# Tail of the step: DMA-accumulate low parts, the last gated pair as a Strassen-style pair, and new homes and timing for the output weights

A Trainium2 kernel in Tile, reviewed for correctness before it was run.

## The reference

~~~python
import math
import jax, jax.numpy as jnp
from jax import lax
import numpy as np
D_MODEL = 1024
BATCH = 1
SEQ = 128
DEPTH = 1
DEC_BATCH = 1
DEC_SEQ = 512
PAST_LEN = 128
GRID_W = 64
D_HYENA = 1024
N_HEADS = 16
HEAD_DIM = 64
D_ATTN = N_HEADS * HEAD_DIM
WIN_ROWS_MAX = 8
WIN_COLS = 16
FILTER_EMB = 33
FILTER_BANDS = (FILTER_EMB - 1) // 2
FILTER_HIDDEN = 64
DECAY_TARGET = 1e-2
FAST_DECAY_PCT = 0.3
SLOW_DECAY_PCT = 1.5
MIN_DECAY = math.log(DECAY_TARGET) / SLOW_DECAY_PCT
MAX_DECAY = math.log(DECAY_TARGET) / FAST_DECAY_PCT
DECAY_SHIFT = 0.05
LN_EPS = 1e-5
ALPHA = (2.0 * DEPTH) ** 0.25
BETA = (8.0 * DEPTH) ** -0.25
D_IN = 4 * D_HYENA + 4 * D_ATTN + 2 * D_MODEL
NEG_INF = -1e30
kernel_name = "hyena_natten_gated_deepnorm_step"
def layer_norm(x, g, b):
    xf = x.astype(jnp.float32)
    mu = xf.mean(-1, keepdims=True)
    var = jnp.square(xf - mu).mean(-1, keepdims=True)
    return ((xf - mu) * lax.rsqrt(var + LN_EPS)).astype(x.dtype) * g + b
def modulation(cond, w_ada, b_ada):
    mod = jax.nn.silu(cond) @ w_ada + b_ada
    return jnp.split(mod, 3, axis=-1)
def short_conv(u, w, b):
    L = u.shape[1]
    up = jnp.pad(u, ((0, 0), (1, 1), (0, 0)))
    return up[:, :L] * w[0] + up[:, 1:L + 1] * w[1] + up[:, 2:L + 2] * w[2] + b
def split_projection(h, w_in, conv_w, conv_b):
    B, L, _ = h.shape
    z = h @ w_in
    hy, g_h, qkv, g_a, m = jnp.split(
        z, [3 * D_HYENA, 4 * D_HYENA, 4 * D_HYENA + 3 * D_ATTN, 4 * D_HYENA + 4 * D_ATTN], axis=-1)
    hy = short_conv(hy, conv_w, conv_b)
    v_h, x1, x0 = jnp.split(hy, 3, axis=-1)
    q, k, v = [t.reshape(B, L, N_HEADS, HEAD_DIM) for t in jnp.split(qkv, 3, axis=-1)]
    return (v_h, x1, x0, g_h), (q, k, v, g_a), m
def hyena_filters(L, f_w1, f_b1, f_w2, f_b2, f_w3, f_freq):
    t = jnp.linspace(0.0, 1.0, L, dtype=jnp.float32)[:, None]
    bands = jnp.linspace(1e-4, FILTER_BANDS - 1, FILTER_BANDS, dtype=jnp.float32)[None]
    w = 2.0 * math.pi * jnp.arange(L, dtype=jnp.float32)[:, None] / L
    z = jnp.concatenate([t, jnp.cos(bands * w), -jnp.sin(bands * w)], axis=-1)
    hf = jnp.sin(f_freq[0] * (z @ f_w1 + f_b1))
    hf = jnp.sin(f_freq[1] * (hf @ f_w2 + f_b2))
    hf = (hf @ f_w3).astype(jnp.float32).reshape(L, 2, D_HYENA)
    deltas = jnp.linspace(MIN_DECAY, MAX_DECAY, D_HYENA, dtype=jnp.float32)
    decay = jnp.exp(-t * jnp.abs(deltas)) + DECAY_SHIFT
    hf = hf * decay[:, None, :]
    return hf[:, 0], hf[:, 1]
def hyena_long_conv(v_h, x1, x0, h_fwd, h_bwd, d_bias):
    L = v_h.shape[1]
    u = v_h * x1
    filt_full = jnp.concatenate([h_fwd, jnp.zeros_like(h_fwd[:1]), h_bwd[:0:-1]], axis=0)
    n = 2 * L
    uf = jnp.fft.rfft(u.astype(jnp.float32), n=n, axis=1)
    ff = jnp.fft.rfft(filt_full, n=n, axis=0)
    y = jnp.fft.irfft(uf * ff[None], n=n, axis=1)[:, :L].astype(u.dtype)
    return (y + u * d_bias) * x0
def context_attention(q, k, v):
    B, L, H, Dh = q.shape
    s = jnp.einsum("bqhd,bkhd->bhqk", q, k).astype(jnp.float32) * (HEAD_DIM ** -0.5)
    p = jax.nn.softmax(s, axis=-1).astype(v.dtype)
    return jnp.einsum("bhqk,bkhd->bqhd", p, v).reshape(B, L, H * Dh)
def neighbourhood_attention(q, k, v, ctx_k, ctx_v, rpb):
    B, L, H, Dh = q.shape
    rows = L // GRID_W
    kh = min(WIN_ROWS_MAX, rows)
    kw = WIN_COLS
    r = jnp.arange(rows)
    col = jnp.arange(GRID_W)
    r0 = jnp.clip(r - kh // 2, 0, rows - kh)
    c0 = jnp.clip(col - kw // 2, 0, GRID_W - kw)
    slab_rows = r0[:, None] + jnp.arange(kh)[None]
    n_slab = kh * GRID_W
    kg = k.reshape(B, rows, GRID_W, H, Dh)[:, slab_rows].reshape(B, rows, n_slab, H, Dh)
    vg = v.reshape(B, rows, GRID_W, H, Dh)[:, slab_rows].reshape(B, rows, n_slab, H, Dh)
    qg = q.reshape(B, rows, GRID_W, H, Dh)
    scale = HEAD_DIM ** -0.5
    s_win = jnp.einsum("brqhd,brkhd->bhrqk", qg, kg).astype(jnp.float32) * scale
    key_row = jnp.broadcast_to(slab_rows[:, :, None], (rows, kh, GRID_W)).reshape(rows, n_slab)
    key_col = jnp.tile(col, kh)
    dr = key_row[:, None, :] - r[:, None, None]
    dc = key_col[None, None, :] - col[None, :, None]
    in_win = (key_col[None, :] >= c0[:, None]) & (key_col[None, :] < c0[:, None] + kw)
    bias = rpb[:, dr + WIN_ROWS_MAX - 1, jnp.clip(dc + WIN_COLS - 1, 0, 2 * WIN_COLS - 2)]
    s_win = jnp.where(in_win[None, None, None], s_win + bias[None].astype(jnp.float32), NEG_INF)
    s_ctx = jnp.einsum("brqhd,bkhd->bhrqk", qg, ctx_k).astype(jnp.float32) * scale
    p = jax.nn.softmax(jnp.concatenate([s_win, s_ctx], axis=-1), axis=-1).astype(v.dtype)
    o = (jnp.einsum("bhrqk,brkhd->brqhd", p[..., :n_slab], vg)
         + jnp.einsum("bhrqk,bkhd->brqhd", p[..., n_slab:], ctx_v))
    return o.reshape(B, L, H * Dh)
def merge_branches(y_h, g_h, y_a, g_a, m, w_bh, w_ba, w_out):
    p_h = (y_h * jax.nn.silu(g_h)) @ w_bh
    p_a = (y_a * jax.nn.silu(g_a)) @ w_ba
    m_h, m_a = jnp.split(jax.nn.sigmoid(m), 2, axis=-1)
    return (m_h * p_h + m_a * p_a) @ w_out
def layer_forward(x, cond, ctx_kv, p):
    shift, scale, gate = modulation(cond, p["w_ada"], p["b_ada"])
    h = x * (1 + scale) + shift
    (v_h, x1, x0, g_h), (q, k, v, g_a), m = split_projection(h, p["w_in"], p["conv_w"], p["conv_b"])
    h_fwd, h_bwd = hyena_filters(x.shape[1], p["filt_w1"], p["filt_b1"], p["filt_w2"],
                                 p["filt_b2"], p["filt_w3"], p["filt_freq"])
    y_h = hyena_long_conv(v_h, x1, x0, h_fwd, h_bwd, p["hyena_d"])
    if ctx_kv is None:
        y_a = context_attention(q, k, v)
        kv_out = (k, v)
    else:
        y_a = neighbourhood_attention(q, k, v, ctx_kv[0], ctx_kv[1], p["rpb"])
        kv_out = None
    out = merge_branches(y_h, g_h, y_a.reshape(g_a.shape), g_a, m, p["w_bh"], p["w_ba"], p["w_out"])
    x_new = layer_norm(ALPHA * x + gate * out, p["ln_g"], p["ln_b"])
    return x_new, kv_out
def setup_inputs(seed: int = 0) -> dict:
    key = jax.random.key(seed)
    ks = jax.random.split(key, 24)
    def nrm(k, shape, s):
        return jax.random.normal(k, shape, jnp.float32) * s
    return {
        "x_prompt": nrm(ks[0], (BATCH, SEQ, D_MODEL), 1.0),
        "x_sample": nrm(ks[1], (DEC_BATCH, DEC_SEQ, D_MODEL), 1.0),
        "c": nrm(ks[2], (DEC_BATCH, D_MODEL), 1.0),
        "cache_k": nrm(ks[3], (DEC_BATCH, DEPTH, PAST_LEN, N_HEADS, HEAD_DIM), 1.0),
        "cache_v": nrm(ks[4], (DEC_BATCH, DEPTH, PAST_LEN, N_HEADS, HEAD_DIM), 1.0),
        "c_ctx": nrm(ks[5], (D_MODEL,), 1.0),
        "w_ada": nrm(ks[6], (DEPTH, D_MODEL, 3 * D_MODEL), 0.5 * D_MODEL ** -0.5),
        "b_ada": nrm(ks[7], (DEPTH, 3 * D_MODEL), 0.02),
        "w_in": nrm(ks[8], (DEPTH, D_MODEL, D_IN), D_MODEL ** -0.5),
        "conv_w": nrm(ks[9], (DEPTH, 3, 3 * D_HYENA), 0.5),
        "conv_b": nrm(ks[10], (DEPTH, 3 * D_HYENA), 0.02),
        "filt_w1": nrm(ks[11], (DEPTH, FILTER_EMB, FILTER_HIDDEN), FILTER_EMB ** -0.5),
        "filt_b1": nrm(ks[12], (DEPTH, FILTER_HIDDEN), 0.1),
        "filt_w2": nrm(ks[13], (DEPTH, FILTER_HIDDEN, FILTER_HIDDEN), FILTER_HIDDEN ** -0.5),
        "filt_b2": nrm(ks[14], (DEPTH, FILTER_HIDDEN), 0.1),
        "filt_w3": nrm(ks[15], (DEPTH, FILTER_HIDDEN, 2 * D_HYENA), 0.1 * FILTER_HIDDEN ** -0.5),
        "filt_freq": 1.0 + nrm(ks[16], (DEPTH, 2, FILTER_HIDDEN), 0.1),
        "hyena_d": nrm(ks[17], (DEPTH, D_HYENA), 0.5),
        "rpb": nrm(ks[18], (DEPTH, N_HEADS, 2 * WIN_ROWS_MAX - 1, 2 * WIN_COLS - 1), 0.1),
        "w_bh": nrm(ks[19], (DEPTH, D_HYENA, D_MODEL), BETA * D_HYENA ** -0.5),
        "w_ba": nrm(ks[20], (DEPTH, D_ATTN, D_MODEL), BETA * D_ATTN ** -0.5),
        "w_out": nrm(ks[21], (DEPTH, D_MODEL, D_MODEL), BETA * D_MODEL ** -0.5),
        "ln_g": 1.0 + nrm(ks[22], (DEPTH, D_MODEL), 0.01),
        "ln_b": nrm(ks[23], (DEPTH, D_MODEL), 0.01),
    }
def reference(x_prompt, x_sample, c, cache_k, cache_v, c_ctx, w_ada, b_ada, w_in, conv_w, conv_b,
              filt_w1, filt_b1, filt_w2, filt_b2, filt_w3, filt_freq, hyena_d, rpb,
              w_bh, w_ba, w_out, ln_g, ln_b):
    xp = x_prompt
    xs = x_sample
    cond_lat = c[:, None, :]
    new_k = []
    new_v = []
    for l in range(DEPTH):
        p = {
            "w_ada": w_ada[l], "b_ada": b_ada[l], "w_in": w_in[l],
            "conv_w": conv_w[l], "conv_b": conv_b[l],
            "filt_w1": filt_w1[l], "filt_b1": filt_b1[l], "filt_w2": filt_w2[l],
            "filt_b2": filt_b2[l], "filt_w3": filt_w3[l], "filt_freq": filt_freq[l],
            "hyena_d": hyena_d[l], "rpb": rpb[l],
            "w_bh": w_bh[l], "w_ba": w_ba[l], "w_out": w_out[l],
            "ln_g": ln_g[l], "ln_b": ln_b[l],
        }
        xp, (k_ctx, v_ctx) = layer_forward(xp, c_ctx, None, p)
        new_k.append(k_ctx)
        new_v.append(v_ctx)
        xs, _ = layer_forward(xs, cond_lat, (cache_k[:, l], cache_v[:, l]), p)
    return (xp, xs, jnp.stack(new_k, axis=1), jnp.stack(new_v, axis=1))
_drawn_inputs = setup_inputs
def setup_inputs(seed=0):
    import zlib
    import numpy as np
    out = dict(_drawn_inputs(seed))
    spreads = {}
    factors = {'c': 2.863,
     'cache_k': 8.0,
     'cache_v': 8.0,
     'conv_w': 3.017,
     'conv_b': 8.0,
     'filt_w1': 4.364,
     'filt_b1': 8.0,
     'filt_w2': 4.569,
     'filt_b2': 8.0,
     'filt_w3': 4.2,
     'filt_freq': 8.0,
     'hyena_d': 4.01,
     'rpb': 8.0,
     'w_bh': 3.058,
     'w_ba': 4.928,
     'w_out': 2.879,
     'ln_g': 5.65,
     'ln_b': 5.817}
    for name, (base, spread) in spreads.items():
        noise = np.random.default_rng([zlib.crc32(name.encode()), seed]).standard_normal(out[name].shape)
        drawn = base * np.exp(spread * noise) if base else spread * noise
        out[name] = __import__('jax').numpy.asarray(drawn.astype(out[name].dtype))
    for name, factor in factors.items():
        out[name] = (out[name] * factor).astype(out[name].dtype)
    return out
~~~

## The kernel before

This version passed the check below.

Parts that the change does not touch are left out, as marked.

~~~python
import math
from contextlib import ExitStack
import numpy as np
import concourse.bass as bass
import concourse.tile as tile
from concourse import mybir
from concourse._compat import with_exitstack
F32 = mybir.dt.float32
F32R = mybir.dt.float32r
AF = mybir.ActivationFunctionType
ALU = mybir.AluOpType
PSUM = bass.MemoryType.PSUM
D = 1024
LP = 128
LS = 512
NK = 8
NT = 640
HALF = 320
PC = 0
SC = 128
B7, B01 = slice(128, 192), slice(192, 320)
GAP = SC + 1
NG = LP + 1 + LS
ALPHA = 2.0 ** 0.25
LN_EPS = 1e-5
DECAY0 = float(np.float32(1.0) + np.float32(0.05))
BIG = 1e30
T_Q, T_K, T_V, T_GA, T_MH, T_MA, T_BH, T_BA, T_WO = 32, 40, 48, 56, 64, 72, 80, 88, 96
PACKS = (
# ... lines 30 to 33 left out
KP = slice(768, 896)
KWIN = ((0, 320), (64, 448), (320, 704), (448, 768))
TWIN = ((0, 320), (320, 704), (320, 704), (704, 1024))
@with_exitstack
def tile_hyena_natten_step(ctx: ExitStack, tc: tile.TileContext, a, o):
    nc = tc.nc
    P = 128
# ... lines 41 to 53 left out
    def weave(main, side, n_main, n_side, late=0):
# ... lines 55 to 61 left out
        for _ in side:
            pass
    def now(gen):
        while True:
            try:
# ... lines 67 to 70 left out
    const = left.enter_context(tc.tile_pool(name="const", bufs=1))
    wp = left.enter_context(tc.tile_pool(name="wp", bufs=2))
    yhp = left.enter_context(tc.tile_pool(name="yhp", bufs=1))
    hp = right.enter_context(tc.tile_pool(name="hp", bufs=1, side="right"))
    ps_mm = ctx.enter_context(tc.tile_pool(name="ps_mm", bufs=4, space=PSUM))
    ps_ax = ctx.enter_context(tc.tile_pool(name="ps_ax", bufs=4, space=PSUM))
    def aux(name):
        return ps_ax.tile([P, 512], F32, tag="aux", name=name)
    def acc(name):
        return ps_mm.tile([P, 512], F32, tag="mm", name=name)
    def split(dst_h, dst_l, src, eng=None):
        hi = nc.scalar.activation(dst_h, src, AF.Copy)
        return hi, (eng or nc.vector).tensor_tensor(dst_l, src, f(dst_h), op=ALU.subtract)
    def row(pool, tag, name, dt=F32, bufs=NK + 1):
        return pool.tile([P, NT], dt, tag=tag, bufs=bufs, name=name)
    out = {"yh": {}}
    dram = ctx.enter_context(tc.tile_pool(name="dram", bufs=1, space=bass.MemoryType.DRAM))
    yh_d, ya_d, mh_d, ma_d = (dram.tile([NK, P, NT], F32, tag=t, name=t) for t in ("yh_d", "ya_d", "mh_d", "ma_d"))
    def load_pack(i):
        pack = const.tile([P, sum(n for _, n in PACKS[i])], F32, tag=f"pack{i}", name=f"pack{i}")
# ... lines 91 to 95 left out
    v_d = dram.tile([4, P, 1280], F32, tag="v_d", name="v_d")
    load_pack(0)
    cc, sel = out["cc"], out["sel"]
    bss = const.tile([P, 2, NK], F32, tag="bss", name="bss")
    hH = hp.tile([P, NK, NT], F32R, tag="hH", name="hH")
    hL = hp.tile([P, NK, NT], F32R, tag="hL", name="hL")
    st = const.tile([P, NK, 32], F32, tag="st", name="st")
    early, raws, banks = {}, {}, {}
    def wraw(i):
        raws[i] = wp.tile([P, 1024], F32, tag="raw", bufs=3, name=f"raw{i}")
        load_to(raws[i][:], a["wall"][i])
    def wtile(i, eng=None, dst=None, width=P):
# ... lines 108 to 111 left out
        if dst is None:
            wh = wp.tile([P, 1024], F32R, tag="wh", name=f"wh{i}")
            wl = wp.tile([P, 1024], F32R, tag="wl", bufs=3, name=f"wl{i}")
# ... lines 115 to 131 left out
    def accumulate(ps, w, k, xh, xl, lead=(0, 1, 2)):
        passes = (w[0], xh), (w[0], xl), (w[1], xh)
        for i in lead:
            wt, x = passes[i]
            for hf in range(2):
# ... lines 137 to 139 left out
                )
    def proj(i, xh=None, xl=None, eng=None, dst=None, low_last=False):
        if i in banks:
            return banks.pop(i)
# ... lines 144 to 162 left out
    hyc = hy.enter_context(tc.tile_pool(name="hyc", bufs=1, side="right"))
    hid = hyc.tile([P, 640], F32R, tag="hid", name="hid")
    hw = hy.enter_context(tc.tile_pool(name="hw", bufs=1, side="right"))
    hwa_stack = ctx.enter_context(ExitStack())
    hwa = hwa_stack.enter_context(tc.tile_pool(name="hwa", bufs=1))
    def temp(tag, name, bufs=1):
        return hw.tile([P, NT], F32, tag=tag, bufs=bufs, name=name)
    blocks = hw.tile([P, 12, 256], F32, tag="E", name="E")[:].rearrange("p a b -> p (a b)")
# ... lines 171 to 173 left out
    MAGIC = 12582912.0
# ... lines 175 to 212 left out
    def prologue():
# ... lines 214 to 227 left out
        SPAN = {0: (0, 128), 1: (128, 256), 2: (256, 512), 3: (512, 1024)}
        parts = {}
        def begin(i):
            if i == 1:
                parts[i] = [[row(yhp, "yh", f"w1{t}{c}", dt)[:, :512] for c in range(2)] for t, dt in (("r", F32), ("h", F32R), ("l", F32R))]
            else:
                parts[i] = [
                    [t[:, 512 * c : 512 * c + 512] for c in range(2)] for t in (
                        wp.tile([P, 1024], F32, tag="raw", bufs=3, name=f"raw{i}"), wp.tile([P, 1024], F32R, tag="wh", name=f"wh{i}"),
                        wp.tile([P, 1024], F32R, tag="wl", bufs=3, name=f"wl{i}"),
# ... lines 238 to 255 left out
        th0 = const.tile([P, 2 * NK], F32, tag="th0", name="th0")
        spare = const.tile([P, 1], F32, tag="spare", name="spare")
# ... lines 258 to 265 left out
        for k in range(NK):
            psa = aux(f"adaT{k}")
            pool, tag = ((hw, "X"), (hyc, "dftL"), (hw, "F"))[k % 3]
            wt = pool.tile([P, 2048], F32, tag=tag, name=f"ada{k}")
# ... lines 270 to 272 left out
            row_ = hwa.tile([P, 2 * P], F32, tag="fb", bufs=3, name=f"row{k}")
# ... lines 274 to 293 left out
            if k == 7:
                out["dft"] = hw.tile([P, 2560], F32, tag="F", name="draw")
# ... lines 296 to 306 left out
            mod = const.tile([P, 2, 2], F32, tag="mod", bufs=4, name=f"mod{k}")
# ... lines 308 to 311 left out
            hx = hwa.tile([P, NT], F32, tag="cv", bufs=2, name=f"hx{k}")
# ... lines 313 to 329 left out
            elif k == 7:
                w9 = hw.tile([P, 2, 1024], F32R, tag="X", name="w9")
# ... lines 332 to 338 left out
    dftH = hyc.tile([P, 2, 5, 2, P], F32R, tag="dftH", name="dftH")
    dftL = hyc.tile([P, 2, 5, 2, P], F32R, tag="dftL", name="dftL")
    gsH = hyc.tile([P, 2, P], F32R, tag="gsH", name="gsH")
    gsL = hyc.tile([P, 2, P], F32R, tag="gsL", name="gsL")
# ... lines 343 to 364 left out
    def load_decay(q, cls):
        pre[q, cls] = hwa.tile([P, 256], F32, tag="dec", bufs=2, name=f"dec{q}_{cls}")
        load_to(pre[q, cls][:], a["decay"][:, q, cls])
    def load_filter(q):
        pre[q] = hwa.tile([P, 512], F32, tag="sd", bufs=2, name=f"w3_{q}")
# ... lines 370 to 372 left out
    def filter_spectrum(q):
# ... lines 374 to 376 left out
        skip = hwa.tile([1, 256], F32, tag="skip", name=f"skip{q}")
        load_to(skip[:], a["hydr"][q : q + 1])
        w3h = hwa.tile([P, 512], F32R, tag="w3h", name=f"w3h_{q}")
        w3l = hwa.tile([P, 512], F32R, tag="w3l", name=f"w3l_{q}")
        def spare(name):
            return hwa.tile([P, 2, 256], F32, tag="fb", bufs=3, name=f"{name}{q}")
# ... lines 383 to 401 left out
        def halves(name, sd):
            sh = hw.tile([P, 2, 256], F32R, tag="shl", bufs=4, name=f"sh{q}_{name}")
            sl = hw.tile([P, 2, 256], F32R, tag="shl", bufs=4, name=f"sl{q}_{name}")
# ... lines 405 to 408 left out
        x = hw.tile([P, 10, 256], F32, tag="F", name=f"F{q}")
# ... lines 410 to 460 left out
    N_FILTER = 11
    zss = []
    for i in range(3):
        zs = hwa.tile([P, 644], F32, tag=f"zs{i}", name=f"zs{i}")
# ... lines 465 to 492 left out
    CS = (slice(0, HALF), slice(HALF, NT))
    def gate(th, p):
        nc.vector.scalar_tensor_tensor(th, th, 1.0, p[:, :HALF], op0=ALU.add, op1=ALU.mult)
    def gate_tile(i, dst, eng=None, low_last=False):
# ... lines 497 to 500 left out
    def quarter_head(q):
        us = []
        out[f"u{q}"] = us
        for i in range(2):
            n = 2 * q + i
            u = hw.tile([P, NG + 1], F32, tag="u", bufs=4, name=f"u{n}")
            x1 = hwa.tile([P, NG + 1], F32, tag="cv", bufs=2, name=f"x1_{n}")
# ... lines 508 to 517 left out
    def quarter_tail(q):
        yh = out["yh"]
        for i in range(2):
            n = 2 * q + i
            x0 = hwa.tile([P, NG + 1], F32, tag="cv", bufs=2, name=f"x0_{n}")
# ... lines 523 to 529 left out
    def long_conv(q):
        us, F, ident = out[f"u{q}"], out[f"F{q}"], out["ident"]
        def src(cls):
# ... lines 533 to 536 left out
            uh = hw.tile([P, 256], F32R, tag="uhl", bufs=4, name=f"uh{q}_{cls}")
            ul = hw.tile([P, 256], F32R, tag="uhl", bufs=4, name=f"ul{q}_{cls}")
            split(uh[:], ul[:], ps[:, :256])
            return (uh[:], ul[:]), (uh[:], ul[:])
        X = hw.tile([P, 10, 256], F32, tag="X", name=f"X{q}")
        E = out[f"E{q}"] = hw.tile([P, 12, 256], F32, tag="E", name=f"E{q}")
# ... lines 543 to 569 left out
        W = E
# ... lines 571 to 575 left out
        R = out[f"R{q}"] = X
# ... lines 577 to 579 left out
    def long_conv_back(q):
# ... lines 581 to 595 left out
        for g, rs_ in enumerate(((0, 2), (1, 3), (4,))):
            pb = aux(f"yb{q}_{g}")
            dst = ye[:, 2 * g : 2 * g + 2] if g < 2 else yp
            for i, r in enumerate(rs_):
                s = pq[:, r : r + 6 : 5] if r < 4 else R[:, 4:10:5]
                ph = hw.tile([P, 2, 256], F32R, tag="shl", bufs=4, name=f"ph{q}_{r}")
                pl = hw.tile([P, 2, 256], F32R, tag="shl", bufs=4, name=f"pl{q}_{r}")
# ... lines 603 to 636 left out
    N_CONV, N_BACK, N_GATED = 10, 7, 2
# ... lines 638 to 648 left out
    SUMS = ("t1", "t3", "t2", "t4")
# ... lines 650 to 655 left out
    def scratch(early, name):
        t = hw.tile([P, NG + 1], F32, tag="u", bufs=4, name=name) if early else at.tile([P, 1024], F32, tag="tm", bufs=4, name=name)
        return two(t[:, :NT])
    def keep(name, r, t):
        pools = [(yhp, "yh", NK + 1)] * 8 if r == 0 else [(tp, "tr", 4)] * 4 + [(sp, "tr", 3)] * 3 + [(at, "tr", 1)]
        for i in range(2):
            pool, tag, bufs = pools[2 * SUMS.index(name) + i]
            tok[name][i][r] = row(pool, tag, f"{name}_{r}{i}", F32R, bufs)
        split(two(tok[name][0][r][:]), two(tok[name][1][r][:]), t)
    def again(name, r):
        t = scratch(False, f"again_{name}{r}")
# ... lines 667 to 669 left out
    def first_sums(r, out_):
        t2, t1 = (scratch(True, f"ts{r}{i}") for i in range(2))
        tc.keep_in_program_order(nc.vector.tensor_tensor(t1, part(hH, r, 0, 1), part(hL, r, 0, 1), op=ALU.add))
        yield
        nc.vector.tensor_tensor(t2, t1, part(hH, r, 0, 0), op=ALU.subtract)
        nc.vector.tensor_tensor(t2, t2, part(hL, r, 0, 0), op=ALU.subtract)
        yield
        keep("t1", r, t2)
        yield
        nc.vector.tensor_tensor(t1, part(hH, r, 1, 1), t1, op=ALU.subtract)
        nc.vector.tensor_tensor(t1, t1, part(hL, r, 1, 1), op=ALU.add)
        yield
        keep("t3", r, t1)
        out_.append(t2)
        yield
    def second_sum(r, t):
        step(t, r, 1, 1, ALU.subtract)
        yield
        keep("t2", r, t)
        yield
    def third_sum(r, t):
# ... lines 691 to 700 left out
    def late_sums():
        t = again("t1", 1)
        yield from second_sum(1, t)
        yield from third_sum(1, t)
        yield from third_sum(0, again("t2", 0))
    def alongside(main, side, every, first=0):
        for i, _ in enumerate(main):
            if i >= first and i % every == 0:
                next(side, None)
            yield
# ... lines 711 to 729 left out
    PS_ = slice(PC, PC + LP)
    SLOT = dict(q=NT, ql=NT, k=896, kl=896, v=5 * 256)
    def slot(j, tag, name, dt=F32):
        pool = out["slots_l" if j % 2 == 0 else "slots_q" if tag[0] == "q" else "slots_r"]
        return pool.tile([P, SLOT[tag]], dt, tag=tag, name=name)
# ... lines 735 to 738 left out
    def q_half(j, hf, src):
# ... lines 740 to 742 left out
        parts = (
            ((slice(256, 576), slice(0, HALF)),) if hf else
            ((slice(0, 128), slice(0, 128)), (slice(128, 256), slice(192, 320)), (slice(576, NT), B7))
        )
        def scale(cs):
            return -0.125 if cs.start == 0 else 0.125
        for cs, ss in parts:
            nc.scalar.activation(q[:, cs], src[:, ss], AF.Copy, scale=scale(cs))
        for cs, ss in parts:
            nc.vector.scalar_tensor_tensor(ql[:, cs], src[:, ss], scale(cs), f(q[:, cs]), op0=ALU.mult, op1=ALU.subtract)
    def queries(j):
        for hf, p in enumerate((yield from proj(T_Q + j, eng="dma", low_last=True))):
            q_half(j, hf, p[:, :HALF])
        yield
    def cached_keys(j):
        raw = out[f"ck{j}"] = const.tile([P, 196], F32, tag="pack1", name=f"ck{j}")[:, :P]
        load_to(raw, a["ck"][j])
    def k_half(j, hf, src, psum=True):
# ... lines 761 to 763 left out
        parts = (
            ((slice(128, 192), whole, src[:, :64]), (slice(320, 832), heads_of, two(src[:, 64:HALF]))) if hf else
            ((slice(704, 768), whole, src[:, B7]), (slice(0, 128), whole, src[:, B01]), (KP, whole, src[:, PS_]))
        )
        for cs, shape, x in parts:
            nc.scalar.activation(shape(k[:, cs]), x, AF.Copy)
        if not hf:
            kp = src[:, PS_]
            if psum:
                kp = const.tile([P, P], F32, tag="kp", name=f"kp{j}")[:]
                nc.scalar.activation(kp, src[:, PS_], AF.Copy)
            nc.sync.dma_start(o["new_kT"][j], kp)
        for cs, shape, x in parts:
            nc.vector.tensor_tensor(shape(kl[:, cs]), x, f(shape(k[:, cs])), op=ALU.subtract)
        if not hf:
            raw = out[f"ck{j}"]
            nc.scalar.activation(heads_of(k[:, 192:704]), raw.unsqueeze(1).to_broadcast([P, 2, P]), AF.Copy)
            for cs in (slice(192, 320), slice(448, 576)):
                nc.vector.tensor_tensor(kl[:, cs], raw, f(k[:, cs]), op=ALU.subtract)
    def keys(j):
        cached_keys(j)
        for hf, p in enumerate((yield from proj(T_K + j, eng="dma", low_last=True))):
            k_half(j, hf, p[:, :HALF])
        yield
    def values(m):
# ... lines 789 to 796 left out
        def passes(k):
            wh, wl = w[k // 4][0][k % 4], w[k // 4][1][k % 4]
            return ((hH, wh, k == 0, False), (hL, wh, False, False), (hH, wl, False, k == NK - 1))
        for half in range(2):
            ks = range(4 * half, 4 * half + 4)
            for k in ks:
                for x, wk, first, last in passes(k):
                    for t in range(4):
                        nc.tensor.matmul(
                            ps[t // 2][:, t % 2 * 256 : t % 2 * 256 + 256], x[:, k, P * t : P * t + P], wk,
                            start=first and t % 2 == 0, stop=last, skip_group_check=True,
                        )
                yield
            if half:
                for i in range(2):
                    nc.scalar.activation(v[i], ps[i][:], AF.Copy)
            else:
                pe = acc(f"ve{m}")
# ... lines 815 to 817 left out
            yield
        nc.scalar.activation(v[2], pe[:, :256], AF.Copy)
        nc.sync.dma_start(o["new_v"][:, m * 256 : m * 256 + 256], v[0][:, :256])
        for i in range(3 if m else 0):
# ... lines 822 to 826 left out
    N_VALUES = 11
    def hand_over():
# ... lines 829 to 831 left out
        out["slots_l"] = left.enter_context(tc.tile_pool(name="slots_l", bufs=1))
        out["slots_q"] = left.enter_context(tc.tile_pool(name="slots_q", bufs=1))
        tp = left.enter_context(tc.tile_pool(name="tp", bufs=1))
# ... lines 835 to 838 left out
    def attention_setup():
        nonlocal at, sp
        while "early_sums" not in out:
            yield
        hy.close()
        sp = ac.enter_context(tc.tile_pool(name="sp", bufs=1, side="right"))
        at = ac.enter_context(tc.tile_pool(name="at", bufs=1, side="right"))
        biases[0] = [bias_tile(h) for h in range(2)]
        for b, c in ((0, 0), (3, 320)):
            for h in range(2):
                edges[b, h] = at.tile([P, 384], F32, tag=f"edge{b}{h}", name=f"edge{b}{h}")
                nc.gpsimd.memset(edges[b, h][:, c : c + 64], 0.0)
        yield
    def bias_tile(hd):
        tm = at.tile([P, 1024], F32, tag="tm", bufs=4, name=f"tm{hd}")
# ... lines 854 to 863 left out
    LIVE = (slice(64, 384), slice(0, 384), slice(0, 384), slice(0, 320))
    def probs(j, b, s, tm):
        lo, hi = TWIN[b]
        res = []
        for h in range(2):
            p = edges[b, h] if b in (0, 3) else at.tile([P, 384], F32, tag="p", bufs=4, name=f"p{j}_{h}_{b}")
            pv = p[:, LIVE[b]]
            sm = at.tile([P, 3], F32, tag="sm", bufs=8, name=f"sm{j}_{h}_{b}")
            ins = nc.vector.tensor_tensor_reduce(
                pv, s[h][:, : hi - lo], tm[h][:, lo:hi], -1.0, 3.0e38, ALU.add, ALU.min, accum_out=sm[:, 0:1]
            )
            if 0 < j < 2 and h == 0:
                tc.keep_in_program_order(ins)
            nc.scalar.activation(pv, pv, AF.Exp, scale=-1.0, bias=sm[:, 0:1], accum_out=sm[:, 1:2])
            nc.vector.reciprocal(sm[:, 2:3], sm[:, 1:2])
            nc.gpsimd.tensor_scalar_mul(pv, pv, sm[:, 2:3])
            res.append(p)
        return res
    CHUNKS = (
# ... lines 883 to 887 left out
    def transposed(j, b, ps):
        res = []
        for h in range(2):
# ... lines 891 to 895 left out
            ptS = at.tile([P, 384 if b % 2 else 512], F32, tag=f"pts{b % 2}", bufs=2, name=f"pts{j}_{h}_{b}")
            nc.scalar.activation(ptS[:, :n], pt[:, :n], AF.Copy)
            res.append(ptS)
        return res
# ... lines 900 to 902 left out
    def block_scores(n, s):
        j, b = divmod(n, 4)
        if b == 0:
            cv = at.tile([P, P], F32, tag="cacheV", bufs=2, name=f"cv{j}")
# ... lines 907 to 910 left out
    def block_probs(n, s):
        j, b = divmod(n, 4)
        st_ = head[j]
        if b == 0:
            pp = st_["pp"] = at.tile([P, 2, P], F32, tag="pp", bufs=2, name=f"pp{j}")
            sm = at.tile([P, 3, 2], F32, tag="smp", bufs=2, name=f"smp{j}")
            for h in range(2):
                nc.vector.tensor_reduce(sm[:, 0, h : h + 1], s[h][:, 384:512], axis=mybir.AxisListType.X, op=ALU.min)
                nc.scalar.activation(
                    pp[:, h], s[h][:, 384:512], AF.Exp, scale=-1.0, bias=sm[:, 0, h : h + 1], accum_out=sm[:, 1, h : h + 1]
                )
        st_[b] = probs(j, b, s, st_["tm"])
        if b == 0:
            nc.vector.reciprocal(sm[:, 2], sm[:, 1])
            for h in range(2):
                nc.gpsimd.tensor_scalar_mul(pp[:, h], pp[:, h], sm[:, 2, h : h + 1])
        if b == 1 and j + 1 < NK:
            biases[j + 1] = [bias_tile(2 * j + 2 + h) for h in range(2)]
    def val(j, t, h):
        c = 256 * t + P * (j % 2) + 64 * h
        return out[f"v{j // 2}"][:, c : c + 64]
    def gated(j, o_, *spans):
        yo = tp.tile([P, P], F32, tag="yo", bufs=3, name=f"yo{j}")
# ... lines 934 to 939 left out
    def block_values(n, o_):
        j, b = divmod(n, 4)
        for i, (t, _) in enumerate(CHUNKS[b]):
            for h in range(2):
                lhs = head[j]["cv"][:, rows(h)] if t is None else val(j, t, h)
                pvm(o_[rows(h)], lhs, head[j]["t", b][h][:, i * P : i * P + P], i == 0, i == 2)
        gated(j, o_, *((slice(192 + P * b, 320 + P * b),) if b < 3 else (slice(576, NT), B7)))
    def prompt_values(j, o_):
        for h in range(2):
            pvm(o_[rows(h)], val(j, 0, h), head[j]["t", 2][h][:, 384:], True, True)
        gated(j, o_, PS_)
    def tiled(i):
# ... lines 952 to 959 left out
        j, b = divmod(2 * i - 4, 4)
        if b == 2 and j >= 0:
            if not spare:
                spare.append(aux(f"op{j}")[:, 384:])
# ... lines 964 to 979 left out
    N_ATT = 4
    def operand(name):
        if name in tok:
            return lambda i, k: tok[name][i][k // 2][:, HALF * (k % 2) : HALF * (k % 2) + HALF]
        i0, j = int(name[1]) - 1, int(name[2]) - 1
        return lambda i, k: (hH, hL)[i][:, 4 * i0 + k, CS[j]]
    ORDER = ("b11", "t2", "t3", "t1", "b21", "t4", "b22")
    RING = ("wh", "wl", "wl", "wh", "wl")
    ready, high, loads = {}, {}, {}
    def behind(ins, other):
        dep = mybir.DependencyInfo(mybir.DependencyClass.NoSync, mybir.DependencyReason.DATA)
        tc.add_manual_dep(ins.ins, other.ins.name, dep, reason="behind")
    def prepare(i0, i1, pin):
        for i in (i0, i1):
            if i not in raws:
                wraw(i)
                loads[i] = last[0]
        ra, rb = raws.pop(i0), raws.pop(i1)
        a11, a12, a21, a22 = (r[:, 512 * h : 512 * h + 512] for r in (ra, rb) for h in range(2))
        src = {0: a11, 4: a12, 5: a22}
        wb = {}
        s_cols = 512 if i0 >= T_BH else NT
        def wsum(j, x, y, op, dst=None):
            src[j] = dst if dst is not None else sp.tile([P, s_cols], F32, tag="s", bufs=3 if i0 >= T_BH else 2, name=f"s{j}_{i0}")[:, :512]
            ins = nc.vector.tensor_tensor(src[j], x, y, op=op)
            if pin and j == 2:
                tc.keep_in_program_order(ins)
        def prep(j):
            if j > 6:
                return
            wb[j] = wp.tile([P, 2, 512], F32R, tag=RING[j % 5], bufs=2 if RING[j % 5] == "wh" else 3, name=f"wb{i0}_{j}")
            high[i0, j] = split(wb[j][:, 0], wb[j][:, 1], src[j])[0]
        wsum(2, a11, a21, ALU.subtract)
        wsum(1, src[2], a22, ALU.subtract)
        for j in range(3):
            prep(j)
        wsum(3, a21, a22, ALU.add)
        wsum(6, a12, src[1], ALU.add, src[1])
        for j in range(3, 5):
            prep(j)
        ready[i0] = wb, prep
    def pair_tile(i0, i1, use, operand=operand):
        def halfrow(tag, bufs, name):
            return sp.tile([P, HALF if i0 >= T_BH else 384], F32, tag=tag, bufs=bufs, name=f"{name}{i0}")[:, :HALF]
        if i0 not in ready:
            prepare(i0, i1, False)
        wb, prep = ready.pop(i0)
        ps = {}
        for j in range(7):
            if j < 4:
                ps["xyvz"[j]] = acc(f"sp{i0}_{j}")[:, :HALF]
            dst, x = ps["xyvzxvz"[j]], operand(ORDER[j])
            for k in range(4):
                wh, wl = (wb[j][:, i, P * k : P * k + P] for i in range(2))
                for i, (wk, xi) in enumerate(((wh, 0), (wh, 1), (wl, 0))):
                    nc.tensor.matmul(
                        dst, wk, x(xi, k), start=j < 4 and k == 0 and i == 0, stop=k == 3 and i == 2, skip_group_check=True,
                    )
                if k == 1:
                    yield
            if j == 0:
                u = halfrow("u", 1, "u")
                nc.scalar.activation(u, dst, AF.Copy)
            elif j == 1:
                nc.vector.tensor_tensor(u, dst, u, op=ALU.add)
            elif j == 4:
                use(0, 0, dst)
            else:
# ... lines 1048 to 1052 left out
            prep(j + 5)
            if j == 3 and i0 in GATED_AT:
                gate_row(after)
                gate_load()
            if j == 3 and (i0, i1) in follow:
                prepare(*follow[i0, i1], True)
            yield
    def queries_keys(j):
        cached_keys(j)
        yield from pair_tile(T_Q + j, T_K + j, lambda i, hf, src: k_half(j, hf, src, False) if i else q_half(j, hf, src))
    def gates_a(j):
        def use(i, hf, src):
            if (i, hf) == (1, 1):
                for n in (j, j + 1):
                    out[f"sg{n}"] = at.tile([P, NT], F32, tag="sg", bufs=2, name=f"sg{n}")
            sg = out[f"sg{j + i}"][:, CS[hf]]
            nc.scalar.activation(sg, src, AF.Tanh, scale=0.5)
            gate(sg, src)
        yield from pair_tile(T_GA + j, T_GA + j + 1, use)
    def mix(m):
        t0, dst = (T_MH, mh_d) if m < 4 else (T_MA, ma_d)
        n0 = 2 * (m % 4)
        def use(i, hf, src):
            th = sp.tile([P, 384], F32, tag="c", bufs=4, name=f"th{m}")[:, :HALF] if hf == i == 0 else src
            nc.scalar.activation(th, src, AF.Tanh, scale=0.5)
            nc.scalar.dma_start(dst[n0 + i][:, CS[hf]], th)
        yield from pair_tile(t0 + n0, t0 + n0 + 1, use)
    N_PAIR = 14
# ... lines 1081 to 1094 left out
    GATED_AT = [runs[0][i][0] for i in (0, 1, 2, 3, 5, 6, 7, 8, 10, 11, 12, 13, 15, 16, 17, 18)]
    weave(hand_over(), chain(gated_conv(2), long_conv(3), long_conv_back(3), gated_conv(3), attention_setup(), late_sums()),
          4 * NK + 3 * N_VALUES + 16, 2 * N_GATED + N_CONV + N_BACK + 7)
    gp = left.enter_context(tc.tile_pool(name="gp", bufs=1))
    gbc = gp.tile([P, 2, D], F32, tag="gbc", name="gbc")
    gate_raw, gate_n = {}, [0]
    def gate_load():
        k = gate_n[0] // 2
        if gate_n[0] % 2 == 0 and k < NK:
            gate_raw[k] = gp.tile([P, D], F32, tag="gr", name=f"gate{k}")[:]
# ... lines 1105 to 1116 left out
    out["slots_r"] = rs.enter_context(tc.tile_pool(name="slots_r", bufs=1))
    def yh_home(i):
        if i < 4:
            return slot(0, ("q", "ql", "k", "kl")[i], f"yhs{i}", F32R)[:, :NT]
        return row(yhp, "yh", f"yhs{i}", F32R)[:] if i < 13 else row(tp, "tr", f"yhs{i}", F32R, 4)[:]
    yhH, yhL, yraw = [], [], {}
    def yh_raw(n):
        if n not in (4, 5):
            if n % 2 == 0:
                out["stage"] = slot(0, "v", f"yhraw{n}")
            yraw[n] = out["stage"][:, NT * (n % 2) : NT * (n % 2) + NT]
        else:
            yraw[n] = slot(1, ("k", "kl")[n % 2], f"yhraw{n}")[:, :NT]
        load_to(yraw[n], yh_d[n])
        if n == 2:
            behind(last[0], loads[mix_(6)[1]])
    def yh_split(n):
        yhH.append(yh_home(2 * n))
        yhL.append(yh_home(2 * n + 1))
        hi, _ = split(yhH[n], yhL[n], yraw[n])
        if n < 2:
            behind(hi, high[T_GA + 6, 6])
        elif n == 2:
            behind(hi, high[mix_(6)[0], 4])
    def last_pair(main):
        for i, _ in enumerate(main):
            if i == 0:
                for n in range(2):
                    yh_raw(n)
                    yh_split(n)
            elif i == 5:
                wraw(T_BH)
                yh_raw(2)
                yh_raw(3)
                wraw(T_BH + 1)
            yield
    def mains(j):
# ... lines 1154 to 1182 left out
    mp = tail.enter_context(tc.tile_pool(name="mp", bufs=1, side="right"))
    sp = tail.enter_context(tc.tile_pool(name="sp2", bufs=1, side="right"))
    lp = left.enter_context(tc.tile_pool(name="lp", bufs=1))
    yaHs, yaLs = (hp.tile([P, NK, NT], F32R, tag=t, name=f"ya_{t}") for t in ("hH", "hL"))
    yaH, yaL = ([t[:, n] for n in range(NK)] for t in (yaHs, yaLs))
    wo = {}
    eps = lp.tile([P, 1], F32, tag="eps", name="eps")
    nc.gpsimd.memset(eps[:], LN_EPS)
    ts = {t: [lp.tile([P, 4, HALF], F32R, tag=f"{t}{i}", name=f"ya_{t}{i}") for i in range(2)] for t in ("t4", "t2", "t3", "t1")}
    def out_weight(k):
        raw = wp.tile([P, D], F32, tag="raw", bufs=3, name=f"wo{k}")
        load_to(raw[:], a["wall"][T_WO + k])
        if k < 4:
            wh, wl = (lp.tile([P, 4 * HALF], F32R, tag=f"{SUMS[k]}{i}", name=f"wo{k}_{i}")[:, :D] for i in range(2))
        else:
            if k == 4:
                wh = slot(0, "v", f"woh{k}", F32R)[:, :D]
            elif k == 5:
                wh = hp.tile([P, NK * NT], F32R, tag="hH", name="woh5")[:, :D]
            else:
                wh = wp.tile([P, D], F32R, tag="wh", name=f"woh{k}")[:]
            if k == 5:
                wl = wp.tile([P, D], F32R, tag="raw", bufs=3, name="wol5")[:]
            else:
                wl = wp.tile([P, D], F32R, tag="wl", bufs=3, name=f"wol{k}")[:]
        wo[k] = wh, wl
        split(wh, wl, raw[:])
    def turned_sums(k):
        b11, b12 = (ya_raw[k][:, cs] for cs in CS)
        b21, b22 = (ya_raw[k + 4][:, cs] for cs in CS)
        prev = {}
        for t, x, y, op in (
            ("t1", b12, b11, ALU.subtract), ("t3", b22, b12, ALU.subtract),
            ("t2", "t1", b22, ALU.subtract), ("t4", "t2", b21, ALU.add),
        ):
            d = prev[t] = sp.tile([P, HALF], F32, tag="c", bufs=4, name=f"y{t}_{k}")[:]
            nc.vector.tensor_tensor(d, prev.get(x) if type(x) is str else x, y, op=op)
            split(ts[t][0][:, k], ts[t][1][:, k], d)
    def ya_operand(name):
        if name in ts:
            return lambda i, k: ts[name][i][:, k]
        i0, j = int(name[1]) - 1, int(name[2]) - 1
        return lambda i, k: (yaH, yaL)[i][4 * i0 + k][:, CS[j]]
    mhp = []
    ya_raw = {}
    YA = (0, 4, 1, 5, 2, 6, 3, 7)
    def ya_row(n):
        ya_raw[n] = slot(1, "q" if n < 4 else "ql", f"yaraw{n}")[:]
        load_to(ya_raw[n], ya_d[n])
        split(yaH[n], yaL[n], ya_raw[n])
        if n > 3:
            turned_sums(n - 4)
    def mh(n):
        return mhp[n // 2][:, NT * (n % 2) : NT * (n % 2) + NT]
    firsts = [proj(T_BH + n, yhH, yhL) for n in range(2)]
    with tc.manual_schedule(engines={mybir.EngineType.PE}):
        for gen in firsts:
            for _ in range(4):
                next(gen)
        firsts = [now(gen) for gen in firsts]
        for n in range(NK):
            ps = firsts[n] if n < 2 else now(proj(T_BH + n, yhH, yhL))
            wraw(T_BH + n + 2)
            if n % 2 == 0:
                mhp.append(mp.tile([P, 2 * NT], F32, tag=f"mh{n}", name=f"mh{n}"))
            load_to(mh(n), mh_d[n])
            for p, cs in zip(ps, CS):
                gate(mh(n)[:, cs], p)
            if n < NK - 2:
                early[T_BH + n + 2] = wtile(T_BH + n + 2)
            ya_row(YA[n])
        mH, mL = yhH, yhL
        mas, pending = {}, []
        def ma(n):
            if n // 2 % 2:
                mas[n] = slot(1, ("q", "ql")[n % 2], f"ma{n}")
            else:
                mas[n] = row(mp, "ma", f"ma{n}", bufs=2)
            load_to(mas[n][:], ma_d[n])
        def merged(n, hf, src):
            th = mas[n][:, CS[hf]]
            gate(th, src)
            pending.append((n, hf, th))
        def finish():
            if not pending:
                return
            n, hf, th = pending.pop(0)
            nc.gpsimd.tensor_tensor(th, th, mh(n)[:, CS[hf]], op=ALU.add)
            split(mH[n][:, CS[hf]], mL[n][:, CS[hf]], th)
        def gate_bias():
            quarter = lp.tile([P, 1], F32R, tag="quarter", name="quarter")
            nc.scalar.activation(quarter[:], eps[:], AF.Copy, scale=0.0, bias=0.25)
            b0 = gp.tile([P, D], F32, tag="gr", name="b0")
            load_to(b0[:], a["rows"][0:1].to_broadcast([P, D]))
            for c in range(2):
                for half in range(2):
                    cs = slice(512 * half, 512 * half + 512)
                    g2 = fin.tile([P, D], F32R, tag="r", bufs=2, name="gt")
                    gh, gl = g2[:, :512], g2[:, 512:]
                    split(gh, gl, gbc[:, c, cs])
                    pg = aux(f"gb{c}{half}")
                    for i, g in enumerate((gh, gl)):
                        nc.tensor.matmul(pg[:], quarter[:].to_broadcast([P, P]), g, start=i == 0, stop=i == 1)
                    nc.vector.scalar_tensor_tensor(gbc[:, c, cs], b0[:, cs], 0.25, pg[:], op0=ALU.mult, op1=ALU.add)
        pairs = [(T_BA + 2 * p, T_BA + 2 * p + 1) for p in range(3)]
        for x, y in zip(pairs, pairs[1:]):
            follow[x] = y
        for p, (i0, i1) in enumerate(pairs):
            for i in (1, 0):
                ma(2 * p + i)
            for i, _ in enumerate(pair_tile(i0, i1, lambda i, hf, src: merged(2 * p + i, hf, src), ya_operand)):
                if i in (1, 3, 5, 7):
                    finish()
                if p == 2 and i == 4:
                    wraw(T_BA + 6)
                    wraw(T_BA + 7)
        for n in (6, 7):
            ps = now(proj(T_BA + n, yaH, yaL))
            ma(n)
            for hf in range(2):
                merged(n, hf, ps[hf][:, :HALF])
            while pending:
                finish()
            for k in (0, 1) if n == 6 else (2, 3):
                out_weight(k)
        for k in (4, 6, 7, 5):
            out_weight(k)
    tail.close()
    fin = ctx.enter_context(tc.tile_pool(name="fin", bufs=1, side="right"))
    bc = fin.tile([P, 2, D], F32, tag="bc", name="bc")
    def out_tile(t, split_cols):
        c0 = PC if t == 0 else SC + (t - 1) * P
        if split_cols:
            po = [aux(f"out{t}_{i}") for i in range(len(split_cols))]
            parts = [[(po[i][:, : n], c, n)] for i, (c, n) in enumerate(split_cols)]
        else:
            parts = [[(acc(f"out{t}_{hf}")[:], hf * 512, 512) for hf in range(2)]]
        for part in parts:
            for k in (0, 1, 2, 3, 4, 6, 7, 5):
                wh, wl = wo[k]
                for m, w, first, last in ((mH, wh, True, False), (mH, wl, False, False), (mL, wh, False, True)):
                    for dst, c, n in part:
                        ins = nc.tensor.matmul(
                            dst, m[k][:, c0 : c0 + P], w[:, c : c + n],
                            start=(first and k == 0), stop=(last and k == 5), skip_group_check=True,
                        )
                        if split_cols and first and k == 0:
                            tc.keep_in_program_order(ins)
        return [x for part in parts for x in part]
    def norm_tile(t, ps, last):
        x = xs[t]
        r = fin.tile([P, D], F32, tag="r", bufs=2, name=f"r{t}")
        st6 = fin.tile([P, 3, 6], F32, tag="st6", bufs=2, name=f"st6_{t}")
# ... lines 1336 to 1341 left out
        mv = fin.tile([P, 4], F32, tag="mv", bufs=2, name=f"mv{t}")
# ... lines 1343 to 1352 left out
    res = hp.tile([P, NK, NT], F32, tag="hL", name="res")[:].rearrange("p k n -> p (k n)")
# ... lines 1354 to 1408 left out
def _layout(inp):
# ... lines 1410 to 1415 left out
    w_v = w_in[:, 48 * 128 : 56 * 128].reshape(2, 4, 128, 4, 256).transpose(3, 0, 2, 1, 4).reshape(8, 128, 1024)
    wall = np.concatenate(
        [ktiles(w_in[:, : 48 * 128]), w_v, ktiles(w_in[:, 56 * 128 :]), ktiles(g["w_bh"][0]), ktiles(g["w_ba"][0]), g["w_out"][0].reshape(8, 128, 1024)], axis=0)
    b_ada = g["b_ada"][0]
# ... lines 1420 to 1435 left out
    ):
# ... lines 1437 to 1439 left out
        part = np.where(ok[None], rpbT[:, :, r0 : r0 + 8 * w], -BIG)
        for cs, seg in zip(cols, np.split(part, len(cols), axis=2)):
            bias[:, :, cs] = seg
    bias = bias.astype(np.float32)
    ck = g["cache_k"][0, 0].reshape(128, 8, 128).transpose(1, 2, 0)
    out = dict(
# ... lines 1446 to 1448 left out
        rows=np.stack([b_ada[2048:], g["ln_g"][0], g["ln_b"][0]]),
        wall=wall, convw=convw, hydr=g["hyena_d"][0].reshape(4, 256),
        fw1=g["filt_w1"][0], fw2=np.concatenate([w2, w2], axis=1), fw3=np.concatenate([w3, w3], axis=0),
        fs1=np.stack([b1, fr[0]], axis=1), fs2=np.concatenate([fs2, fs2], axis=0),
# ... lines 1453 to 1464 left out
_OUTS = dict(y=(5, 128, 1024), new_kT=(8, 128, 128), new_v=(128, 1024))
def kernel(**inputs):
# ... lines 1467 to 1470 left out
    a = {n: nc.dram_tensor(n, v.shape, mybir.dt.from_np(v.dtype), kind="ExternalInput").ap() for n, v in arrays.items()}
    o = {n: nc.dram_tensor(n, s, F32, kind="ExternalOutput").ap() for n, s in _OUTS.items()}
# ... lines 1473 to 1482 left out
~~~

## The change

The tail is rebalanced so that VectorE and GpSimd do less elementwise work. The low half of some split operands is formed by writing the negated rounded value and letting an accumulating DMA add the full value back. The branch merge likewise becomes an accumulating DMA. Tiles 94 and 95 join the seven-product pair scheme, and the first four output weights are prepared while that pair runs, in buffers that have already gone idle.

~~~diff
--- before.py
+++ after.py
@@ -1007,9 +1007,14 @@
         def prep(j):
             if j > 6:
                 return
             wb[j] = wp.tile([P, 2, 512], F32R, tag=RING[j % 5], bufs=2 if RING[j % 5] == "wh" else 3, name=f"wb{i0}_{j}")
-            high[i0, j] = split(wb[j][:, 0], wb[j][:, 1], src[j])[0]
+            if i0 > T_BA and j in (4, 5):
+                nc.scalar.activation(wb[j][:, 1], src[j], AF.Copy, scale=-1.0)
+                nc.gpsimd.dma_start(wb[j][:, 1], a["wall"][i0 + (j == 5)][:, 512 * (j > 0) : 512 * (j > 0) + 512], accum_op=ALU.add)
+                high[i0, j] = nc.scalar.activation(wb[j][:, 0], src[j], AF.Copy)
+            else:
+                high[i0, j] = split(wb[j][:, 0], wb[j][:, 1], src[j])[0]
         wsum(2, a11, a21, ALU.subtract)
         wsum(1, src[2], a22, ALU.subtract)
         for j in range(3):
             prep(j)
@@ -1191,10 +1196,12 @@
     ts = {t: [lp.tile([P, 4, HALF], F32R, tag=f"{t}{i}", name=f"ya_{t}{i}") for i in range(2)] for t in ("t4", "t2", "t3", "t1")}
     def out_weight(k):
         raw = wp.tile([P, D], F32, tag="raw", bufs=3, name=f"wo{k}")
         load_to(raw[:], a["wall"][T_WO + k])
-        if k < 4:
-            wh, wl = (lp.tile([P, 4 * HALF], F32R, tag=f"{SUMS[k]}{i}", name=f"wo{k}_{i}")[:, :D] for i in range(2))
+        if k < 3:
+            wh, wl = (lp.tile([P, 4 * HALF], F32R, tag=f"{('t2', 't3', 't1')[k]}{i}", name=f"wo{k}_{i}")[:, :D] for i in range(2))
+        elif k == 3:
+            wh, wl = (mp.tile([P, 2 * NT], F32R, tag=f"mh{2 * i}", name=f"wo3_{i}")[:, :D] for i in range(2))
         else:
             if k == 4:
                 wh = slot(0, "v", f"woh{k}", F32R)[:, :D]
             elif k == 5:
@@ -1266,10 +1273,18 @@
         def finish():
             if not pending:
                 return
             n, hf, th = pending.pop(0)
-            nc.gpsimd.tensor_tensor(th, th, mh(n)[:, CS[hf]], op=ALU.add)
-            split(mH[n][:, CS[hf]], mL[n][:, CS[hf]], th)
+            if True:
+                nc.gpsimd.dma_start(th, mh(n)[:, CS[hf]], accum_op=ALU.add)
+            else:
+                nc.vector.tensor_tensor(th, th, mh(n)[:, CS[hf]], op=ALU.add)
+            if True:
+                nc.scalar.activation(mL[n][:, CS[hf]], th, AF.Copy, scale=-1.0)
+                nc.gpsimd.dma_start(mL[n][:, CS[hf]], th, accum_op=ALU.add)
+                nc.scalar.activation(mH[n][:, CS[hf]], th, AF.Copy)
+            else:
+                split(mH[n][:, CS[hf]], mL[n][:, CS[hf]], th)
         def gate_bias():
             quarter = lp.tile([P, 1], F32R, tag="quarter", name="quarter")
             nc.scalar.activation(quarter[:], eps[:], AF.Copy, scale=0.0, bias=0.25)
             b0 = gp.tile([P, D], F32, tag="gr", name="b0")
@@ -1283,30 +1298,23 @@
                     pg = aux(f"gb{c}{half}")
                     for i, g in enumerate((gh, gl)):
                         nc.tensor.matmul(pg[:], quarter[:].to_broadcast([P, P]), g, start=i == 0, stop=i == 1)
                     nc.vector.scalar_tensor_tensor(gbc[:, c, cs], b0[:, cs], 0.25, pg[:], op0=ALU.mult, op1=ALU.add)
-        pairs = [(T_BA + 2 * p, T_BA + 2 * p + 1) for p in range(3)]
+        OUT_AT = {3: 0, 5: 1, 7: 2, 9: 3}
+        pairs = [(T_BA + 2 * p, T_BA + 2 * p + 1) for p in range(4)]
         for x, y in zip(pairs, pairs[1:]):
             follow[x] = y
         for p, (i0, i1) in enumerate(pairs):
             for i in (1, 0):
                 ma(2 * p + i)
             for i, _ in enumerate(pair_tile(i0, i1, lambda i, hf, src: merged(2 * p + i, hf, src), ya_operand)):
                 if i in (1, 3, 5, 7):
                     finish()
-                if p == 2 and i == 4:
-                    wraw(T_BA + 6)
-                    wraw(T_BA + 7)
-        for n in (6, 7):
-            ps = now(proj(T_BA + n, yaH, yaL))
-            ma(n)
-            for hf in range(2):
-                merged(n, hf, ps[hf][:, :HALF])
-            while pending:
-                finish()
-            for k in (0, 1) if n == 6 else (2, 3):
-                out_weight(k)
-        for k in (4, 6, 7, 5):
+                if p == 3 and i in OUT_AT:
+                    out_weight(OUT_AT[i])
+        while pending:
+            finish()
+        for k in (4, 6, 7, 5)[0:]:
             out_weight(k)
     tail.close()
     fin = ctx.enter_context(tc.tile_pool(name="fin", bufs=1, side="right"))
     bc = fin.tile([P, 2, D], F32, tag="bc", name="bc")
~~~

## The check

The check is the build for the chip, then a run in the instruction-level simulator with its race detector on. The run must end, and the outputs must be finite and agree with the reference within bounds. The ways it can end:

A. it passes
B. a data race: two accesses to the same memory (SBUF, PSUM or DRAM) that nothing orders, a PSUM bank conflict among them
C. a semaphore race: a wait that different increments can meet, or an increment or clear that is not ordered with a wait and can change what the wait sees
D. deadlock or hang: instructions wait on each other for ever, whether the build finds the cycle, the simulator stops, or the run times out
E. NaN or inf turns up in an output or on the way
F. wrong values: finite, but they differ from the reference by more than the check allows
G. a read of memory that was never written or still holds another tile's data, or an access out of bounds
H. the build refuses the kernel: no space, an operand or instruction that the hardware rules do not allow, or a check of the builder such as low-precision accumulation
I. the chip stops the program with an error

## The review, before the run

**Output weight homes (highest risk).** Weights 0 to 2 take `lp` tags `t2`, `t3`, `t1`.
- `ORDER` reads t2 at j=1, t3 at j=2 and t1 at j=3. `pair_tile` yields twice per product, so those products end at i=3, 5 and 7.
- `OUT_AT = {3: 0, 5: 1, 7: 2, 9: 3}` matches that exactly. `t4` is read at j=5, so it is not free at i=9, which explains the separate home for weight 3.

Weight 3 goes into `mp.tile([P, 2 * NT], F32R, tag=f"mh{2 * i}", ...)`.
- The earlier owners, `mh0` and `mh2`, are last read by `finish()` for rows 0 to 3, during p=1 and p=2. Taking those slots is safe.
- The lifetime at the other end is not. `mp = tail.enter_context(...)`, and `tail.close()` runs before `fin` is opened on the same right side.
- `out_tile` is defined after that close and reads `wo[k]` for k in `(0, 1, 2, 3, 4, 6, 7, 5)`. Every output tile therefore reads weight 3 from a closed pool.
- All other homes (`lp`, `slots_l`, `hp`, `wp`) lie outside `tail`.

`mp` holds 4 × 5120 B of `mh` plus 5120 B of `ma`. `fin` needs 8192 B for `bc` and 2 × 4096 B for `r`, plus small tiles, so it very likely falls on `mh0` or `mh2`.
- A tile's release depends on all its accessors, here including the matmuls of the last `out_tile`.
- `bc` or `r` then waits for the last output matmul. Five output tiles of 1024 columns need at least ten banks, and PSUM has eight.
- Later output matmuls need `norm_tile` to drain earlier banks, and `norm_tile` needs `r`, and presumably `bc`, from `fin`. That closes a cycle over slots, which the build would report.
- If `fin` overlaps none of `mp`, two `r` slots might drain enough banks to escape.
- If the builder rejects use after close, the build refuses. If it releases at the close, the matmuls read overwritten bytes.

No visible line resolves this.

**Low parts through DMA.** `scale=-1.0` into F32R gives −hi, and adding the source gives lo.
- `src[4]` is a12 and `src[5]` is a22. The DRAM slice `wall[i0 + (j == 5)][:, 512:1024]` names the same data. `wsum(6, ...)` overwrites `src[1]`, not a12.
- The condition `i0 > T_BA` selects pairs 90, 92 and 94 only.
- The Trainium skill's "DMA: Bandwidth & Descriptors" allows accumulate and cast only from GpSimd and says a float32r destination always casts. Both new forms issue from `nc.gpsimd`.
- Remaining doubt: if the cast rounded the source before the add, lo would become zero and precision would drop.

**finish().** `th` gets `mh` by DMA, then ACT writes `mL`, the DMA adds `th`, and ACT writes `mH`. All are tracked tiles, so each step is ordered after the earlier ones it conflicts with. Destinations do not repeat within one DMA.

**`mas` slots.** Rows 6 and 7 reuse `q`/`ql` from rows 2 and 3, whose four `finish()` calls run at i=7 of p=1 and i=1, 3, 5 of p=2, before `ma(7)` and `ma(6)`. Safe. The final `while pending` drains p=3.

**`raw`, `wh`, `wl`, `s` rings.** `prep(6)` is emitted by the end of j=1, so `out_weight(0)` at i=3 finds one free `raw` slot of three, and later weights recycle 94 and 95. `wl` ends with weights 4, 6, 7 in three slots; `wh` ends with 6, 7 in two. Safe.

**PSUM.** Pair p=3 takes four `acc` banks like the earlier pairs, and `out_weight` takes none. Accumulation flags are unchanged.

**Uninitialised reads.** Each weight tile is written over the full `:D` range that is read. Safe.

**Least trust:** the `mp` home of weight 3, read after `tail.close()`.

A 0.28, B 0.06, C 0.01, D 0.31, E 0.02, F 0.07, G 0.10, H 0.14, I 0.01.

Forecast: D

## The result

The version deadlocked.

~~~text
DeadlockException: Deadlock detected!
Tile out2_0_10476 (needed by I-10478, InstMatmult from kernel.py::1333) is waiting for a slot of tag 'mm' of pool 'ps_mm' (bufs=4); all of that tag's slots are held by out0_0_10314, out0_1_10315, out1_0_10411, out1_1_10412.
If the tiles on a line above must be live at the same time, raise bufs= for their tag or give some of them another tag.
  line 1481, in kernel: with tile.TileContext(nc, schedule_with_timeline_sim=True) as tc:
~~~

## The repair

A later version passed the same check. Against the failing version:

~~~diff
--- before.py
+++ after.py
@@ -1191,26 +1191,26 @@
     yaHs, yaLs = (hp.tile([P, NK, NT], F32R, tag=t, name=f"ya_{t}") for t in ("hH", "hL"))
     yaH, yaL = ([t[:, n] for n in range(NK)] for t in (yaHs, yaLs))
     wo = {}
     eps = lp.tile([P, 1], F32, tag="eps", name="eps")
     nc.gpsimd.memset(eps[:], LN_EPS)
     ts = {t: [lp.tile([P, 4, HALF], F32R, tag=f"{t}{i}", name=f"ya_{t}{i}") for i in range(2)] for t in ("t4", "t2", "t3", "t1")}
     def out_weight(k):
         raw = wp.tile([P, D], F32, tag="raw", bufs=3, name=f"wo{k}")
         load_to(raw[:], a["wall"][T_WO + k])
-        if k < 3:
-            wh, wl = (lp.tile([P, 4 * HALF], F32R, tag=f"{('t2', 't3', 't1')[k]}{i}", name=f"wo{k}_{i}")[:, :D] for i in range(2))
+        if k in (0, 1, 2, 4):
+            t = {0: "t2", 1: "t3", 2: "t1", 4: "t4"}[k]
+            wh, wl = (lp.tile([P, 4 * HALF], F32R, tag=f"{t}{i}", name=f"wo{k}_{i}")[:, :D] for i in range(2))
         elif k == 3:
-            wh, wl = (mp.tile([P, 2 * NT], F32R, tag=f"mh{2 * i}", name=f"wo3_{i}")[:, :D] for i in range(2))
+            wh = slot(0, "v", f"woh{k}", F32R)[:, :D]
+            wl = gp.tile([P, D], F32R, tag="gr", name=f"wol{k}")[:]
         else:
-            if k == 4:
-                wh = slot(0, "v", f"woh{k}", F32R)[:, :D]
-            elif k == 5:
+            if k == 5:
                 wh = hp.tile([P, NK * NT], F32R, tag="hH", name="woh5")[:, :D]
             else:
                 wh = wp.tile([P, D], F32R, tag="wh", name=f"woh{k}")[:]
             if k == 5:
                 wl = wp.tile([P, D], F32R, tag="raw", bufs=3, name="wol5")[:]
             else:
                 wl = wp.tile([P, D], F32R, tag="wl", bufs=3, name=f"wol{k}")[:]
         wo[k] = wh, wl
         split(wh, wl, raw[:])
@@ -1268,32 +1268,24 @@
             load_to(mas[n][:], ma_d[n])
         def merged(n, hf, src):
             th = mas[n][:, CS[hf]]
             gate(th, src)
             pending.append((n, hf, th))
         def finish():
             if not pending:
                 return
             n, hf, th = pending.pop(0)
-            if True:
-                nc.gpsimd.dma_start(th, mh(n)[:, CS[hf]], accum_op=ALU.add)
-            else:
-                nc.vector.tensor_tensor(th, th, mh(n)[:, CS[hf]], op=ALU.add)
-            if True:
-                nc.scalar.activation(mL[n][:, CS[hf]], th, AF.Copy, scale=-1.0)
-                nc.gpsimd.dma_start(mL[n][:, CS[hf]], th, accum_op=ALU.add)
-                nc.scalar.activation(mH[n][:, CS[hf]], th, AF.Copy)
-            else:
-                split(mH[n][:, CS[hf]], mL[n][:, CS[hf]], th)
+            nc.vector.tensor_tensor(th, th, mh(n)[:, CS[hf]], op=ALU.add)
+            split(mH[n][:, CS[hf]], mL[n][:, CS[hf]], th)
         def gate_bias():
             quarter = lp.tile([P, 1], F32R, tag="quarter", name="quarter")
             nc.scalar.activation(quarter[:], eps[:], AF.Copy, scale=0.0, bias=0.25)
-            b0 = gp.tile([P, D], F32, tag="gr", name="b0")
+            b0 = wp.tile([P, D], F32, tag="raw", bufs=3, name="b0")
             load_to(b0[:], a["rows"][0:1].to_broadcast([P, D]))
             for c in range(2):
                 for half in range(2):
                     cs = slice(512 * half, 512 * half + 512)
                     g2 = fin.tile([P, D], F32R, tag="r", bufs=2, name="gt")
                     gh, gl = g2[:, :512], g2[:, 512:]
                     split(gh, gl, gbc[:, c, cs])
                     pg = aux(f"gb{c}{half}")
                     for i, g in enumerate((gh, gl)):
~~~

## Which parts matter

Each of these was run through the same check:

- only the part of the repair at lines 1200 to 1207 (from `if k < 3:`) of the failing version: deadlocked ("DeadlockException: Deadlock detected! / Tile b0_10366 (needed by I-10367, InstDMACopy from kernel.py::50) is waiting for a slot of tag 'gr' of pool 'gp' (bufs=1); all of that tag's slots are held by wol3_10230. / Tile out2_0_10476 (needed by I-10478, InstMatmult from kernel.py::1333) is waiting for a slot of tag 'mm' of pool 'ps_mm' (bufs=4); all of that tag's slots are held by out0_0_10314, out0_1_10315, out1_0_10411, out1_1_10412.")
- only the part of the repair at lines 1277 to 1286 (from `if True:`) of the failing version: deadlocked, as before
- only the part of the repair at lines 1290 to 1290 (from `b0 = gp.tile([P, D], F32, tag="gr", name="b0")`) of the failing version: deadlocked, as before
- the repair without its part at lines 1200 to 1207 (from `if k < 3:`) of the failing version: deadlocked, as before
- the repair without its part at lines 1277 to 1286 (from `if True:`) of the failing version: passed the check
- the repair without its part at lines 1290 to 1290 (from `b0 = gp.tile([P, D], F32, tag="gr", name="b0")`) of the failing version: deadlocked ("DeadlockException: Deadlock detected! / Tile b0_10350 (needed by I-10351, InstDMACopy from kernel.py::50) is waiting for a slot of tag 'gr' of pool 'gp' (bufs=1); all of that tag's slots are held by wol3_10217. / Tile out2_0_10460 (needed by I-10462, InstMatmult from kernel.py::1325) is waiting for a slot of tag 'mm' of pool 'ps_mm' (bufs=4); all of that tag's slots are held by out0_0_10298, out0_1_10299, out1_0_10395, out1_1_10396.")

## Why

**Fault.** The failing version gives output weight 3 a home in a pool that closes before the weight is used: `wh, wl = (mp.tile([P, 2 * NT], F32R, tag=f"mh{2 * i}", name=f"wo3_{i}")[:, :D] for i in range(2))`. `mp` is entered on `tail`, and `tail.close()` stands directly before `fin` is opened on the same right side. `out_tile` comes after that and reads `wo[k]` for `k in (0, 1, 2, 3, 4, 6, 7, 5)` in every call. Weight 3 therefore keeps its `mp` bytes until the last output tile's matmuls have read it.

**Sizes.** The four `mh` tags take 5120 B each and `ma` takes 2 × 2560 B per partition. `fin` needs 8192 B for `bc` and 2 × 4096 B for `r`, besides small tiles. If `fin` starts where `mp` started and `bc` and `r` lie first, in that order, `bc` covers `mh0` and part of `mh2`, and the first `r` slot covers the rest of `mh2`. The real addresses are not shown.

**Order of events.**
- In code order, by tile numbers, out0 comes first, then out1, then out2. Each tile without `split_cols` takes two `acc` slots, and tag `mm` has four, so out0 and out1 fill it.
- `out2_0`, the later tile, waits for one of those four slots.
- The slots are presumably freed when the output is normalised (most of `norm_tile` is left out). `norm_tile` takes `r`, `st6` and `mv` from `fin`.
- The `fin` tiles for out0 and out1 are needed before the last matmul that reads weight 3 can run, yet by default a pool on the bytes of a released pool waits for all of that pool's users, and here that matmul is one of them.
- That matmul lies beyond `out2_0`, so the cycle closes.

The message prints only the `mm` wait. The link through `fin` is inferred; a wait for the bytes of a closed pool is probably not listed because it is not a wait for a slot of a tag.

**Repair.** The block from `if k < 3:` is necessary: without it the rest deadlocks as before. It puts weight 3 in `slot(0, "v", ...)` and in `gp` tag `gr`, both in pools outside `tail`. Weight 4 gives up the `v` slot and goes to `t4`. Weights 0 to 2 keep their homes. Weight 4's old home is the one it had in the version that passed, which points to the move of weight 3 as the part of the block that matters.

That block alone still deadlocks, now also with `b0` waiting for `gr`, held by `wol3`. This is a consequence of the new home. `b0` used the only `gr` slot and is first written after `wol3`. `gate_bias` needs it to form `gbc`, presumably needed by the normalisation, while `wol3` lives to the last output matmul that reads it. Moving `b0` to `wp` tag `raw` removes that second cycle; alone, it leaves the first deadlock as before.

The two pieces together pass, as the repair without its `finish()` part shows. They cure the fault, because no live weight remains in `tail`. The `finish()` part has nothing to do with it: alone it deadlocks as before, and without it the check passes. The accumulating DMAs in `prep` and the fourth pair stay in the version that passes, so they are not at fault.

**Not settled.** No run separates weight 3 from weight 4 inside the block, and none shows which `fin` tile waits. Moving only weight 3 to a free place outside `tail` should suffice (not run).

## On a chip

The build stops with the deadlock, so no program reaches a chip and no wrong result could appear there. This rests on the tool message, which comes from the `TileContext` at build time; what a chip would do with such an order is not shown.

## The review in hindsight

The review named the cause and the right letter. The deciding step was to set the new home against the pool's lifetime: "Every output tile therefore reads weight 3 from a closed pool", followed by the chain from `fin` through `norm_tile` back to the banks.

One step is loose: "Five output tiles of 1024 columns need at least ten banks, and PSUM has eight." The limit that binds is the tag. `acc` has `bufs=4` and each unsplit output tile takes two slots, so the third tile is already stuck, as the message says. Counting the tag would have shown that the cycle needs only out0 and out1 undrained.

The margin was also thin, 0.31 for D against 0.28 for A, under "No visible line resolves this." Whether `fin` lands on the weight's bytes was indeed not visible, but the review's own sizes already made an overlap very likely.

## What to carry to other kernels

When a change moves a long-lived tile into an idle buffer, check both ends of its life: that the earlier owner is finished, and that the pool stays open and the slot unclaimed until the last reader. Here a weight left in a closed pool, and then the same weight in a one-slot tag that `b0` also needed, each deadlocked the build. Count PSUM slots by tag, not by the whole memory: two output tiles already filled the four slots of `mm`.
